# A change to a kernel

A Trainium2 kernel in Tile for eight cores. Each change is traced through the code before it is run; then its result is given, and at the end why.

## The inputs

From the reference program:

~~~python
D_MODEL = 1024
BATCH = 1
SEQ = 512
DEPTH = 1
N_HEADS = 8
HEAD_DIM = 64
N_KV_GROUPS = 2
HEADS_PER_GROUP = N_HEADS // N_KV_GROUPS
ATTN_WIDTH = N_HEADS * HEAD_DIM
KV_WIDTH = N_KV_GROUPS * HEAD_DIM
CMP_BLOCK = 32
CMP_STRIDE = 16
CMP_HIDDEN = 128
SEL_BLOCK = 64
SEL_TOP = 16
WINDOW = 512
Q_CHUNK = 64
FORCE_BONUS = 1.0e4
NEG_INF = -1.0e30
CONV_CH = 512
CONV_WIDTH = 31
FFN_DIM = 2816
FFN_CONV_WIDTH = 3
NORM_EPS = 1e-6
IN_SIZES = (ATTN_WIDTH, KV_WIDTH, KV_WIDTH, KV_WIDTH, KV_WIDTH, KV_WIDTH, KV_WIDTH,
            3 * N_HEADS, 2 * CONV_CH, 2 * D_MODEL)
N_IN = sum(IN_SIZES)
kernel_name = "hybrid_nsa_conformer_convffn"
_drawn_inputs = setup_float32
def setup_float32(seed: int = 0) -> dict:
    key = jax.random.key(0)
    keys = jax.random.split(key, 32)
    counter = [0]
    f32 = jnp.float32
    def nxt():
        k = keys[counter[0]]
        counter[0] += 1
        return k
    def dense(shape, fan_in):
        return jax.random.normal(nxt(), shape, f32) * fan_in ** -0.5
    def gain(shape):
        return 1.0 + 0.05 * jax.random.normal(nxt(), shape, f32)
    def small(shape, scale=0.02):
        return scale * jax.random.normal(nxt(), shape, f32)
    L = DEPTH
    return {
        "x": jax.random.normal(nxt(), (BATCH, SEQ, D_MODEL), f32),
        "norm1_g": gain((L, D_MODEL)),
        "w_in": dense((L, D_MODEL, N_IN), D_MODEL),
        "cmp_pe_k": small((L, CMP_BLOCK, HEAD_DIM), 0.1),
        "cmp_pe_v": small((L, CMP_BLOCK, HEAD_DIM), 0.1),
        "cmp_k_w1": dense((L, CMP_BLOCK * HEAD_DIM, CMP_HIDDEN), CMP_BLOCK * HEAD_DIM),
        "cmp_k_w2": dense((L, CMP_HIDDEN, HEAD_DIM), CMP_HIDDEN),
        "cmp_v_w1": dense((L, CMP_BLOCK * HEAD_DIM, CMP_HIDDEN), CMP_BLOCK * HEAD_DIM),
        "cmp_v_w2": dense((L, CMP_HIDDEN, HEAD_DIM), CMP_HIDDEN),
        "w_attn_br": dense((L, ATTN_WIDTH, D_MODEL), ATTN_WIDTH),
        "conv_dw_w": dense((L, CONV_WIDTH, CONV_CH), CONV_WIDTH),
        "conv_dw_b": small((L, CONV_CH)),
        "conv_ln_g": gain((L, CONV_CH)),
        "conv_ln_b": small((L, CONV_CH)),
        "w_conv_br": dense((L, CONV_CH, D_MODEL), CONV_CH),
        "w_out": dense((L, D_MODEL, D_MODEL), D_MODEL),
        "norm2_g": gain((L, D_MODEL)),
        "ffn_w_up": dense((L, D_MODEL, 2 * FFN_DIM), D_MODEL),
        "ffn_dw_w": dense((L, FFN_CONV_WIDTH, 2 * FFN_DIM), FFN_CONV_WIDTH),
        "ffn_dw_b": small((L, 2 * FFN_DIM)),
        "ffn_w_down": dense((L, FFN_DIM, D_MODEL), FFN_DIM),
        "final_g": gain((D_MODEL,)),
    }
def setup_float32(seed=0):
    import zlib
    import numpy as np
    out = dict(_drawn_inputs(seed))
    spreads = {}
    factors = {'cmp_pe_k': 42.055,
     'cmp_pe_v': 3.037,
     'conv_dw_b': 3.883,
     'conv_ln_g': 2.867,
     'conv_ln_b': 8.0,
     'ffn_dw_b': 4.175,
     'cmp_k_w1': 2.701}
    for name, (base, spread) in spreads.items():
        noise = np.random.default_rng([zlib.crc32(name.encode()), seed]).standard_normal(out[name].shape)
        drawn = base * np.exp(spread * noise) if base else spread * noise
        out[name] = __import__('jax').numpy.asarray(drawn.astype(out[name].dtype))
    for name, factor in factors.items():
        out[name] = (out[name] * factor).astype(out[name].dtype)
    return out
def setup_inputs():
    return {k: jnp.asarray(v).astype(jnp.bfloat16) for k, v in setup_float32(0).items()}
~~~

## The kernel

This version passes the check below. Parts that the changes do not touch are left out, as marked.

~~~python
import numpy as np
import concourse.bass as bass
from concourse import mybir
from concourse.masks import make_identity
BF = mybir.dt.bfloat16
F32 = mybir.dt.float32
ACT = mybir.ActivationFunctionType
ALU = mybir.AluOpType
AX = mybir.AxisListType
GROUPS = [list(range(8))]
EPS = 1e-6
NEG = -1.0e30
def input_shard_spec():
    return {}
def kernel(tc, ins, outs):
    nc = tc.nc
    V, S, P, T = nc.vector, nc.scalar, nc.gpsimd, nc.tensor
    pid = nc.sync.partition_id()
    pidv = nc.vector.partition_id()
    grp = pid // 4
    lq = pid % 4
    x = ins["x"][0]
# ... lines 23 to 25 left out
    SYNC = mybir.DependencyInfo(mybir.DependencyClass.Sync, mybir.DependencyReason.DATA)
    with tc.sbuf_pool(name="c", bufs=1) as cp, tc.sbuf_pool(name="wk", bufs=3) as wk, \
         tc.psum_pool(name="ps", bufs=1) as pp:
        def mm_ps(shape, name, tag="mm", bufs=4):
            return pp.tile(shape, F32, name=name, tag=tag, bufs=bufs)
        def tr_ps(shape, name, dt=BF):
            return pp.tile(shape, dt, name=name, tag="tr", bufs=2)
        def sb(shape, name, dt=BF):
            return cp.tile(shape, dt, name=name)
        def w2k(shape, name, dt=F32):
            return wk.tile(shape, dt, name=name, tag="w2k", bufs=8)
        def ld(out, in_, after=None):
            i = nc.sync.dma_start(out=out, in_=in_)
            if after is not None:
                tc.add_manual_dep(i.ins, after.ins.name, SYNC, reason="keep the DMA queue short")
            return i
        zT = sb([128, 8, 64], "zT")
        oR = sb([128, 8, 64], "oR")
        gR = sb([128, 8, 2, 64], "gR")
# ... lines 45 to 49 left out
        with tc.collective(replica_groups=GROUPS,
                           shared_outs=[zT[0:64], oR[0:64], gR[:], hidR[:], h2T[0][:], h2T[1][:], r2B[:]] + [d[:] for d in dnR] + [fin[:]],
                           sems=12) as cc, tc.manual_schedule():
            sem = list(cc.sems)
            def xchg(dst, src, **kw):
                s = sem.pop(0)
                inc = cc.remote_dma_broadcast_einops(dst, src, remote_sem=s, **kw)
                cc.wait_inc(s, inc, acquire=[dst])
            xr = [wk.tile([128, 1024], BF, name=f"xr{i}", tag="xr", bufs=4) for i in range(4)]
# ... lines 59 to 63 left out
            w_gm = sb([128, 8, 256], "w_gm")
            g8 = sb([8, 128], "g8")
            slope = sb([128, 1], "slope", F32)
# ... lines 67 to 70 left out
            vec = sb([24, 128], "vec")
            fw = sb([8, 352], "fw")
            x_own = sb([64, 1024], "x_own")
            w_cb = sb([128, 4, 1024], "w_cb")
            w_at = sb([128, 4, 1024], "w_at")
            w_ot = sb([128, 8, 1024], "w_ot")
# ... lines 77 to 108 left out
            ld(w_gm[:], w_in[:, :, bass.ds(pid * 256 + 2328, 256)])
            def ld_rows(t, nm, i, after=None):
                ld(t[:, 2 * i:2 * i + 2, :], ins[nm][0].rearrange("(k p) n -> p k n", p=128)[:, 2 * i:2 * i + 2, :], after)
            def ld_up(i, after):
                for av in range(2):
                    ld(w_up[:, 2 * i:2 * i + 2, av, :],
                       ins["ffn_w_up"][0].rearrange("(k p) n -> p k n", p=128)[:, 2 * i:2 * i + 2, bass.ds(pid * 352 + 2816 * av, 352)], after)
# ... lines 116 to 122 left out
            ident = sb([128, 128], "ident")
# ... lines 124 to 138 left out
            po = pp.tile([64, 512], F32, name="ps_o", tag="acc", bufs=1)
# ... lines 140 to 150 left out
            master = sb([128, 512], "master", F32)
            r1 = sb([128, 4], "r1", F32)
            r1h = sb([128, 4], "r1h", F32)
            r1B = sb([128, 512], "r1B", F32)
            psr = pp.tile([128, 512], F32, name="ps_r", tag="u", bufs=1)
            def warm(n):
                for _ in range(n):
                    T.matmul(po[:], lhsT=wz[:, 0:64], rhs=wz[:], start=False, stop=False)
            def xtile(i):
                ps = tr_ps([128, 8, 128], "ps_xt")
                for k in range(8):
                    T.transpose(ps[:, k, :], xr[i][:, 128 * k:128 * k + 128], ident[:])
                V.tensor_tensor(hT[:, :, 128 * i:128 * i + 128], ps[:], g1T[:].unsqueeze(2).broadcast_to([128, 8, 128]), ALU.mult)
            def xscale(i):
                junk = w2k([128, 1024], "junk", BF)
                ss = sb([128, 1], f"ss{i}", F32)
                S.activation(junk[:], xr[i][:], ACT.Square, accum_out=ss[:])
                m = sb([128, 1], f"m1{i}", F32)
                P.tensor_scalar(m[:], ss[:], 1.0 / 1024, EPS, ALU.mult, ALU.add)
                P.tensor_tensor(r1[:, i:i + 1], m[:], nhalf[:, 0:1], ALU.pow)
                d = sb([128, 128], f"d1{i}", F32)
                P.tensor_scalar(d[:], ident[:], r1[:, i:i + 1], None, ALU.mult)
                return d
            def xbcast(i, d):
                T.matmul(psr[:, 128 * i:128 * i + 128], lhsT=ones32[:], rhs=d[:], start=True, stop=True)
            def proj(w, sl):
                n = sl.stop - sl.start
                ps = mm_ps([128, n], "ps_p")
                for k in range(8):
                    T.matmul(ps[:], lhsT=w(k), rhs=hT[:, k, sl], start=(k == 0), stop=(k == 7))
                return ps
            def pv(h):
                ps = mm_ps([128, 2, 131], "ps_v")
                for kt in range(2):
                    for k in range(8):
                        T.matmul(ps[:, kt, :], lhsT=hT[:, k, 256 * h + 128 * kt:256 * h + 128 * kt + 128], rhs=w_v[:, k, :], start=(k == 0), stop=(k == 7))
                for kt in range(2):
                    i = 2 * h + kt
                    S.activation(vR[:, i, :], ps[:, kt, 0:128], ACT.Copy, scale=r1[:, i:i + 1])
                    S.activation(gt[:, i, :], ps[:, kt, 128:131], ACT.Tanh, scale=r1h[:, i:i + 1])
            lc = lambda k: w_c[:, k, :, :].rearrange("p u c -> p (u c)")
            lqq = lambda k: w_q[:, k, :, :].rearrange("p u c -> p (u c)")
            lb = lambda k: w_b[:, k, :, :].rearrange("p u c -> p (u c)")
            lcv = lambda k: w_cv[:, k, :, :].rearrange("p u c -> p (u c)")
            H = [slice(0, 256), slice(256, 512)]
            FULL = slice(0, 512)
# ... lines 197 to 199 left out
            def attn_a(i):
                n = 128 * (i + 1)
                pss = []
                for b in range(2):
                    ps = mm_ps([128, 512], "ps_s")
                    T.matmul(ps[:, 0:n], lhsT=qd[64 * b:64 * b + 64, 128 * i:128 * i + 128], rhs=ksw[64 * b:64 * b + 64, 0:n], start=True, stop=True)
                    pss.append(ps)
                for b in range(2):
                    sneg = w2k([128, 512], "sneg")
                    nmx = wk.tile([128, 1], F32, name="nmx", bufs=8)
                    V.tensor_tensor_reduce(out=sneg[:, 0:n], in0=pss[b][:, 0:n], in1=master[:, 512 - n:512], scale=-1.0, scalar=3.0e38,
                                           op0=ALU.add, op1=ALU.min, accum_out=nmx[:])
                    pr = wk.tile([128, 512], BF, name="pr", bufs=6)
                    S.activation(pr[:, 0:n], sneg[:, 0:n], ACT.Exp, bias=nmx[:], scale=-1.0, accum_out=den[:, i, b:b + 1])
                    prs[i, b] = pr
            def attn_b(i):
                n = 128 * (i + 1)
                V.reciprocal(co[:, i, :], den[:, i, :])
                V.scalar_tensor_tensor(co[:, i, :], gt[:, i, 1:3], 1.0, co[:, i, :], ALU.add, ALU.mult)
                prT = []
                for b in range(2):
                    pq = wk.tile([128, 512], BF, name="pq", bufs=2)
                    V.tensor_scalar(pq[:, 0:n], prs[i, b][:, 0:n], co[:, i, b:b + 1], None, ALU.mult)
                    pst = tr_ps([128, 4, 128], "ps_pt")
                    for kt in range(i + 1):
                        T.transpose(pst[:, kt, :], pq[:, 128 * kt:128 * kt + 128], ident[:])
                    t = wk.tile([128, 4, 128], BF, name="prT", bufs=4)
                    if b == 0:
                        V.tensor_copy(t[:, 0:i + 1, :], pst[:, 0:i + 1, :])
                    else:
                        S.activation(t[:, 0:i + 1, :], pst[:, 0:i + 1, :], ACT.Copy)
                    prT.append(t)
                return prT
            def attn_c(i, prT):
                for b in range(2):
                    for kt in range(i + 1):
                        T.matmul(po[:, 128 * i:128 * i + 128], lhsT=vR[:, kt, 64 * b:64 * b + 64], rhs=prT[b][:, kt, :], start=False, stop=False)
            xtile(0)
            d0 = xscale(0)
            xtile(1)
            d1 = xscale(1)
            warm(1)
            xtile(2)
            d2 = xscale(2)
            S.activation(w_q[:, :, 1, :], w_q[:, :, 0, :], ACT.Copy)
            xbcast(0, d0)
            psc0 = proj(lc, H[0])
            xtile(3)
            xbcast(1, d1)
            S.activation(r1B[:, 0:256], psr[:, 0:256], ACT.Copy)
            d3 = xscale(3)
            V.tensor_tensor(ksw[:, H[0]], psc0[:], r1B[:, H[0]], ALU.mult)
            V.tensor_scalar(master[:], dist[:], slope[:], None, ALU.mult)
            P.affine_select(master[:], master[:], pattern=[[-1, 512]], base=384, channel_multiplier=1, compare_op=ALU.is_ge, fill=NEG)
            psq0 = proj(lqq, H[0])
            V.scalar_tensor_tensor(qd[:, H[0]], psq0[:], 0.125, r1B[:, H[0]], ALU.mult, ALU.mult)
            P.tensor_scalar(r1h[:], r1[:], 0.5, None, ALU.mult)
            P.tensor_copy(cw[:, 64:128], cw[:, 0:64])
            psc1 = proj(lc, H[1])
            attn_a(0)
            xbcast(2, d2)
            xbcast(3, d3)
            S.activation(r1B[:, 256:512], psr[:, 256:512], ACT.Copy)
            V.tensor_tensor(ksw[:, H[1]], psc1[:], r1B[:, H[1]], ALU.mult)
            psq1 = proj(lqq, H[1])
            attn_a(1)
            V.scalar_tensor_tensor(qd[:, H[1]], psq1[:], 0.125, r1B[:, H[1]], ALU.mult, ALU.mult)
            ps = tr_ps([128, 32], "ps_cw")
            T.transpose(ps[:], cw[:], ident[0:32, 0:32])
            cwT = sb([128, 32], "cwT", F32)
            V.tensor_copy(cwT[:], ps[:])
            id2 = sb([128, 64], "id2")
            for hh in range(2):
                P.tensor_scalar(id2[64 * hh:64 * hh + 64, :], ident[64 * hh:64 * hh + 64, 64 * hh:64 * hh + 64], 0.5, None, ALU.mult)
            for hh in range(2):
                n = 16 - hh
                P.tensor_tensor(dg[64 * hh:64 * hh + 64, 0:n, :], id2[64 * hh:64 * hh + 64, :].unsqueeze(1).broadcast_to([64, n, 64]),
                                cwT[64 * hh:64 * hh + 64, hh:31:2].unsqueeze(2).broadcast_to([64, n, 64]), ALU.mult)
            pv(0)
            pscv = proj(lcv, FULL)
            prT0 = attn_b(0)
            ps = tr_ps([128, 8], "ps_pe")
            T.transpose(ps[:], pe8[:], ident[0:8, 0:8])
            peT = sb([128, 8], "peT", F32)
            S.activation(peT[:], ps[:], ACT.Copy)
            prT1 = attn_b(1)
            ag = w2k([128, 512], "ag")
            V.tensor_tensor(ag[:], pscv[:], r1B[:], ALU.mult)
            thc = w2k([64, 512], "thc")
            S.activation(thc[:], ag[64:128, :], ACT.Tanh, scale=0.5)
            attn_a(2)
            V.scalar_tensor_tensor(z2[0:64, 30:542], thc[:], 1.0, ag[0:64, :], ALU.add, ALU.mult)
            V.tensor_copy(z2[64:128, 29:541], z2[0:64, 30:542])
            psb = proj(lb, FULL)
            V.tensor_tensor(kcv[:, 0:512], psb[:], r1B[:], ALU.mult)
            blk = sb([128, 8, 31], "blk")
            V.tensor_tensor(blk[:], kcv[:, bass.ds((pidv % 4) * 8, 496)].rearrange("p (n l) -> p l n", l=16)[:, 0:8, :],
                            peT[:].unsqueeze(2).broadcast_to([128, 8, 31]), ALU.add)
            pv(1)
            attn_c(0, prT0)
            attn_c(1, prT1)
            psh = [tr_ps([128, 31], "ps_h", F32) for i in range(2)]
            for l in range(8):
                for i in range(2):
# ... lines 304 to 306 left out
            hidev = V.tensor_copy(hidO[:, 1, :], psh[1][:])
            xchg(hidR[:], hidO[:].rearrange("p i n -> p (i n)"), repeat="R p n -> S p R n")
            ld_rows(w_ot, "w_out", 0, hidev)
            ld_rows(w_ot, "w_out", 1, hidev)
            attn_a(3)
            psd = mm_ps([128, 256], "ps_dw")
            for i in range(16):
                for h in range(2):
                    T.matmul(psd[64 * h:64 * h + 64, :], lhsT=dg[:, i, :], rhs=z2[:, 256 * h + 2 * i:256 * h + 2 * i + 256], start=(i == 0), stop=(i == 15))
            prT2 = attn_b(2)
            zO = sb([64, 512], "zO")
            for h in range(2):
                zev = S.activation(zO[:, 256 * h:256 * h + 256], psd[64 * h:64 * h + 64, :], ACT.Identity, bias=cwT[64 * h:64 * h + 64, 31:32])
            xchg(zT[0:64], zO[:], rearrange="R p (S f) -> S p R f")
            ld_rows(w_ot, "w_out", 2, zev)
            prT3 = attn_b(3)
            attn_c(2, prT2)
            attn_c(3, prT3)
            psg0 = proj(lambda k: w_gm[:, k, 0:128], FULL)
            distc = sb([128, 4, 31], "distc", F32)
            P.iota(distc[:], [[-128, 4], [16, 31]], base=31, channel_multiplier=-1, allow_small_or_imprecise_dtypes=True)
            mskc = sb([128, 4, 31], "mskc", F32)
            P.tensor_scalar(mskc[:], distc[:], 0.0, NEG, ALU.is_gt, ALU.mult)
            validc = sb([128, 4, 31], "validc", F32)
            P.tensor_scalar(validc[:], distc[:], 0.0, None, ALU.is_le)
            biasc = sb([128, 4, 31], "biasc", F32)
            V.scalar_tensor_tensor(biasc[:], distc[:], slope[:], mskc[:], ALU.mult, ALU.add)
            ps = tr_ps([128, 24], "ps_vec")
            T.transpose(ps[:], vec[:], ident[0:24, 0:24])
            vecT = sb([128, 24], "vecT", F32)
            S.activation(vecT[:], ps[:], ACT.Copy)
            g2T, gfT = vecT[:, 0:8], vecT[:, 8:16]
            lnT = sb([128, 8], "lnT", F32)
            P.tensor_scalar(lnT[:], vecT[:, 16:24], 0.5, None, ALU.mult)
            ps = tr_ps([128, 3, 8], "ps_fw")
            for i in range(3):
                m = 128 if i < 2 else 96
                T.transpose(ps[0:m, i, :], fw[:, 128 * i:128 * i + m], ident[0:8, 0:8])
            fwT = sb([128, 3, 8], "fwT", F32)
            S.activation(fwT[:, 0:2, :], ps[:, 0:2, :], ACT.Copy)
            S.activation(fwT[0:96, 2, :], ps[0:96, 2, :], ACT.Copy)
            fdg = sb([128, 3, 3, 128], "fdg")
            for t in range(3):
                m = 128 if t == 0 else 96
                i, av = (3 + t) // 2, (3 + t) % 2
                P.tensor_tensor(fdg[0:m, t, :, 0:m], ident[0:m, 0:m].unsqueeze(1).broadcast_to([m, 3, m]),
                                fwT[0:m, i, 4 * av:4 * av + 3].unsqueeze(2).broadcast_to([m, 3, m]), ALU.mult)
            hid = sb([128, 62], "hid", F32)
            V.tensor_reduce(hid[:], hidR[:, bass.ds((pidv // 4) * 4, 4), :].rearrange("p r n -> p n r"), AX.X, ALU.add)
            t1 = sb([128, 62], "t1", F32)
            V.tensor_tensor(t1[:], hid[:], hid[:], ALU.mult)
            V.tensor_scalar(t1[:], t1[:], 0.044715, 1.0, ALU.mult, ALU.add)
            V.tensor_tensor(t1[:], t1[:], hid[:], ALU.mult)
            S.activation(t1[:], t1[:], ACT.Tanh, scale=0.7978845608028654)
            ge = sb([128, 2, 31], "ge")
            V.scalar_tensor_tensor(ge[:].rearrange("p i n -> p (i n)"), t1[:], 1.0, hid[:], ALU.add, ALU.mult)
            psk = mm_ps([64, 31], "ps_kc")
            T.matmul(psk[:], lhsT=w2[:, 0, :], rhs=ge[:, 0, :], start=True, stop=True)
            kcT = sb([64, 31], "kcT")
            V.tensor_scalar(kcT[:], psk[:], 0.5, None, ALU.mult)
            psv = mm_ps([31, 64], "ps_vc")
            T.matmul(psv[:], lhsT=ge[:, 1, :], rhs=w2[:, 1, :], start=True, stop=True)
            vc = sb([31, 64], "vc")
            S.activation(vc[:], psv[:], ACT.Copy, scale=0.5)
            pssc = mm_ps([128, 4, 31], "ps_sc")
            for i in range(4):
                T.matmul(pssc[:, i, :], lhsT=qd[0:64, 128 * i:128 * i + 128], rhs=kcT[:], start=True, stop=True)
            V.tensor_copy(zT[64:128, 0:8:2, :], zT[0:64, 1:8:2, :])
            zz = zT[:, 0:8:2, :]
            psm = mm_ps([128, 64], "ps_mu")
            for i in range(4):
                T.matmul(psm[:], lhsT=ones[:], rhs=zT[:, 2 * i, :], start=(i == 0), stop=(i == 3))
            sc = sb([128, 4, 31], "sc", F32)
            V.tensor_tensor(sc[:], pssc[:], biasc[:], ALU.add)
            zc = sb([128, 4, 64], "zc", F32)
            V.scalar_tensor_tensor(zc[:], psm[:].unsqueeze(1).broadcast_to([128, 4, 64]), -1.0 / 512, zz, ALU.mult, ALU.add)
            mc = sb([128, 4], "mc", F32)
            V.tensor_reduce(mc[:], sc[:], AX.X, ALU.max)
            zq = sb([128, 4, 64], "zq")
            S.activation(zq[:], zc[:], ACT.Square)
            V.tensor_tensor(sc[:], sc[:], mc[:].unsqueeze(2).broadcast_to([128, 4, 31]), ALU.subtract)
            S.activation(sc[:], sc[:], ACT.Exp)
            psvr = mm_ps([64, 1], "ps_var")
            for i in range(4):
                T.matmul(psvr[:], lhsT=zq[:, i, :], rhs=ones[:, 0:1], start=(i == 0), stop=(i == 3))
            rv = sb([64, 1], "rv", F32)
            V.tensor_scalar(rv[:], psvr[:], 1.0 / 512, EPS, ALU.mult, ALU.add)
            rvr = sb([64, 1], "rvr", F32)
            P.tensor_tensor(rvr[:], rv[:], nhalf[0:64, 0:1], ALU.pow)
            pc = sb([128, 4, 31], "pc")
            V.tensor_tensor(pc[:], sc[:], validc[:], ALU.mult)
            denc = sb([128, 4], "denc", F32)
            V.tensor_reduce(denc[:], pc[:], AX.X, ALU.add)
            V.tensor_scalar(denc[:], denc[:], 1e-30, None, ALU.max)
            coc = sb([128, 4], "coc", F32)
            V.reciprocal(coc[:], denc[:])
            V.scalar_tensor_tensor(coc[:], gt[:, :, 0], 1.0, coc[:], ALU.add, ALU.mult)
            pcs = sb([128, 4, 31], "pcs")
            V.tensor_tensor(pcs[:], pc[:], coc[:].unsqueeze(2).broadcast_to([128, 4, 31]), ALU.mult)
            psct = tr_ps([31, 4, 128], "ps_ct")
            for i in range(4):
                T.transpose(psct[:, i, :], pcs[:, i, :], ident[:])
            def bcast_rows(r, name):
                d = sb([64, 64], name + "_d", F32)
                V.tensor_scalar(d[:], ident[0:64, 0:64], r, None, ALU.mult)
                pb = mm_ps([128, 64], name + "_ps")
                T.matmul(pb[:], lhsT=ones32[0:64, :], rhs=d[:], start=True, stop=True)
                return pb
            pcT = sb([31, 512], "pcT")
            V.tensor_copy(pcT[:], psct[:].rearrange("p i q -> p (i q)"))
            T.matmul(po[:], lhsT=vc[:], rhs=pcT[:], start=False, stop=True)
            oS = sb([64, 512], "oS")
            pb = bcast_rows(rvr[:], "lnb")
            oev = S.activation(oS[:], po[:], ACT.Copy, scale=0.5)
            xchg(oR[0:64], oS[:], rearrange="R p (S f) -> S p R f")
            ld_rows(w_ot, "w_out", 3, oev)
            for i in range(4):
                ld_up(i, oev)
            psg1 = proj(lambda k: w_gm[:, k, 128:256], FULL)
            V.tensor_tensor(zc[:], zc[:], pb[:].unsqueeze(1).broadcast_to([128, 4, 64]), ALU.mult)
            for i in range(4):
                V.tensor_scalar(zc[:, i, :], zc[:, i, :], lnT[:, i:i + 1], lnT[:, 4 + i:5 + i], ALU.mult, ALU.add)
            tz = sb([128, 4, 64], "tz", F32)
            S.activation(tz[:], zc[:], ACT.Tanh)
            gO = sb([128, 2, 512], "gO")
            gtmp = [w2k([128, 512], f"gtmp{j}") for j in range(2)]
            V.tensor_tensor(gtmp[0][:], psg0[:], r1B[:], ALU.mult)
            S.activation(gO[:, 0, :], gtmp[0][:], ACT.Tanh, scale=0.5)
            zs = sb([128, 4, 64], "zs")
            V.scalar_tensor_tensor(zs[:], tz[:], 1.0, zc[:], ALU.add, ALU.mult)
            V.tensor_tensor(gtmp[1][:], psg1[:], r1B[:], ALU.mult)
            S.activation(gO[:, 1, :], gtmp[1][:], ACT.Tanh, scale=0.5)
            xchg(gR[:], gO[:], rearrange="R p j (S f) -> S p R j f")
            dummy = sb([1, 4], "dummy", F32)
            S.activation(dummy[:], nhalf[0:1, :], ACT.Silu)
            ps = tr_ps([128, 8, 64], "ps_xt2")
            for k in range(8):
                T.transpose(ps[:, k, :], x_own[:, 128 * k:128 * k + 128], ident[0:64, 0:64])
            xT = sb([128, 8, 64], "xT", F32)
            S.activation(xT[:], ps[:], ACT.Copy)
            V.tensor_copy(oR[64:128, 0:8:2, :], oR[0:64, 1:8:2, :])
            gRf = gR[:].rearrange("p r j f -> p (r j) f")
            psyc = mm_ps([128, 8, 64], "ps_yc")
            for n in range(8):
                for i in range(4):
                    T.matmul(psyc[:, n, :], lhsT=w_cb[:, i, 128 * n:128 * n + 128], rhs=zs[:, i, :], start=(i == 0), stop=(i == 3))
            psya = mm_ps([128, 8, 64], "ps_ya")
            mT = sb([128, 8, 64], "mT")
            ma = sb([128, 8, 64], "ma", F32)
            mb = sb([128, 8, 64], "mb", F32)
            V.scalar_tensor_tensor(mb[:], gRf[:, 8:16, :], 1.0, psyc[:], ALU.add, ALU.mult)
            for hf in range(2):
                sl = slice(4 * hf, 4 * hf + 4)
                for n in range(4 * hf, 4 * hf + 4):
                    for i in range(4):
# ... lines 462 to 464 left out
            psw = pp.tile([128, 512], F32, name="ps_warm", tag="u", bufs=1)
            def warm2(n):
                for _ in range(n):
                    T.matmul(psw[:], lhsT=wz[:, 0:128], rhs=wz[:], start=True, stop=True)
# ... lines 469 to 488 left out
            pus = [pp.tile([128, 512], F32, name="ps_u", tag="mm", bufs=4) for t in range(4)] + \
                  [pp.tile([128, 512], F32, name="ps_u4", tag="u", bufs=1), pp.tile([128, 512], F32, name="ps_u5", tag="acc", bufs=1)]
            acts = [sb([128, 512], f"act{i}") for i in range(3)]
            us = {}
            pcs_ = {}
            def up(t, hf):
                i, av = tiles[t]
                m = 128 if i < 2 else 96
                for k in range(4):
                    T.matmul(pus[t][0:m, :], lhsT=w_up[:, 4 * hf + k, av, 128 * i:128 * i + m], rhs=h2T[hf][:, k, :, :].rearrange("p r f -> p (r f)"),
                             start=(hf == 0 and k == 0), stop=(hf == 1 and k == 3))
# ... lines 500 to 510 left out
            V.tensor_copy(r2O[:], pb[:])
            xchg(r2B[:], r2O[:], repeat="R p f -> S p R f")
            r2f = r2B[:].rearrange("p r f -> p (r f)")
            up(2, 0)
            up(3, 0)
            def scale(t):
                m = 128 if t < 4 else 96
                u = wk.tile([128, 512], BF, name="u_ffn", bufs=4)
                V.tensor_tensor(u[0:m, :], pus[t][0:m, :], r2f[0:m, :], ALU.mult)
                us[t] = u
            def conv_pe(t):
                m = 128 if t < 4 else 96
                pc = tr_ps([128, 512], "ps_c3", F32)
                for j in (2, 1, 0):
                    sh = 2 - j
                    T.matmul(pc[0:m, sh:512], lhsT=fdg[0:m, t - 3, j, 0:m], rhs=us[t][0:m, 0:512 - sh], start=(j == 2), stop=(j == 0))
                pcs_[t] = pc
            def conv_dve(t):
                i, av = tiles[t]
                fwc = fwT[:, i, 4 * av:4 * av + 4]
                y = w2k([128, 512], "y_ffn")
                S.activation(y[:], us[t][:], ACT.Identity, bias=fwc[:, 3:4], scale=fwc[:, 2:3])
                V.scalar_tensor_tensor(y[:, 1:], us[t][:, 0:511], fwc[:, 1:2], y[:, 1:], ALU.mult, ALU.add)
                V.scalar_tensor_tensor(y[:, 2:], us[t][:, 0:510], fwc[:, 0:1], y[:, 2:], ALU.mult, ALU.add)
                pcs_[t] = y
            def gate(i):
                m = 128 if i < 2 else 96
                sl = w2k([128, 512], "sl")
                if i < 2:
                    S.activation(sl[:], pcs_[2 * i][:], ACT.Silu)
                else:
                    S.activation(sl[0:m, :], pcs_[4][0:m, :], ACT.Silu, bias=fwT[0:m, 2, 3:4])
                if i < 1:
                    V.tensor_tensor(acts[i][:], sl[:], pcs_[2 * i + 1][:], ALU.mult)
                else:
                    V.scalar_tensor_tensor(acts[i][0:m, :], pcs_[2 * i + 1][0:m, :], fwT[0:m, i, 7:8], sl[0:m, :], ALU.add, ALU.mult)
            up(0, 1)
            scale(0)
            up(1, 1)
            scale(1)
            conv_dve(0)
            up(2, 1)
            scale(2)
            up(3, 1)
            scale(3)
            conv_dve(1)
            up(4, 0)
            up(4, 1)
            conv_pe(3)
            gate(0)
            conv_dve(2)
            scale(4)
            gate(1)
            up(5, 0)
            up(5, 1)
            scale(5)
            def down(pd, n, i):
                m = 128 if i < 2 else 96
                T.matmul(pd[:], lhsT=w_dn[0:m, i, 128 * n:128 * n + 128], rhs=acts[i][0:m, :], start=(i == 0), stop=(i == 2))
            x2 = sb([128, 8, 64], "x2", F32)
            x2g = sb([128, 8, 64], "x2g")
            sq3 = sb([128, 8, 64], "sq3")
            dnO = [wk.tile([128, 2, 512], BF, name=f"dnO{i}", tag="xr", bufs=4) for i in range(4)]
            pds = [mm_ps([128, 512], "ps_d") for n in range(4)] + [pp.tile([128, 512], F32, name="ps_d4", tag="u", bufs=1)]
            for n in range(3):
                down(pds[n], n, 0)
            conv_pe(4)
            for n in range(3, 5):
                down(pds[n], n, 0)
            conv_pe(5)
            gate(2)
            pds.append(pp.tile([128, 512], F32, name="ps_d5", tag="acc", bufs=1))
            down(pds[5], 5, 0)
# ... lines 584 to 625 left out
~~~

## The check

Each version is built for the chip and then run in the instruction-level simulator with its race detector on. The run must end, and the outputs must be finite and agree with the reference within bounds. A version can fail by a data race, a semaphore race, a deadlock, NaN or inf, wrong values, a read of memory that it has not written, or a refusal by the build. The simulator fills memory that was never written with NaN and refuses most reads of bytes that still belong to an earlier tile. Tile gives a tile its slot at its first write; tiles of one tag take their slots in the order in which the code first writes them, while other ready work may be reordered; a deadlock over slots is found when the kernel is built. The race detector takes semaphore waits and drains, with what follows from them, as order. Queue order serves between TensorE's matmuls and transposes, except in the row-tile case below; on another engine it does not order a compute instruction's write after an earlier compute instruction's read, whatever the distance. It also counts as data races, when nothing orders them, two engines on one PSUM bank and 32-partition quadrant, reads included; two matmuls from different row tiles of one tiling mode into one bank and quadrant; and two Pool instructions in which different Q7 cores both read or both write the same 16 partitions, the cores being counted from each operand's start partition. A wait on an engine's compute instruction covers its earlier compute instructions. Most reads of SBUF or PSUM bytes last written under another tensor's name are refused, padding included.

## Change 1, to the kernel above

~~~diff
--- before.py
+++ after.py
@@ -173,14 +173,14 @@
                 return d
             def xbcast(i, d):
                 T.matmul(psr[:, 128 * i:128 * i + 128], lhsT=ones32[:], rhs=d[:], start=True, stop=True)
-            def proj(w, sl):
+            def proj(w, sl, tag="mm", bufs=4):
                 n = sl.stop - sl.start
-                ps = mm_ps([128, n], "ps_p")
+                ps = mm_ps([128, n], "ps_p", tag, bufs)
                 for k in range(8):
                     T.matmul(ps[:], lhsT=w(k), rhs=hT[:, k, sl], start=(k == 0), stop=(k == 7))
                 return ps
-            def pv(h):
-                ps = mm_ps([128, 2, 131], "ps_v")
+            def pv(h, tag="mm"):
+                ps = mm_ps([128, 2, 131], "ps_v", tag, 1 if tag == "u" else 4)
                 for kt in range(2):
                     for k in range(8):
                         T.matmul(ps[:, kt, :], lhsT=hT[:, k, 256 * h + 128 * kt:256 * h + 128 * kt + 128], rhs=w_v[:, k, :], start=(k == 0), stop=(k == 7))
@@ -223,7 +223,7 @@
                     pst = tr_ps([128, 4, 128], "ps_pt")
                     for kt in range(i + 1):
                         T.transpose(pst[:, kt, :], pq[:, 128 * kt:128 * kt + 128], ident[:])
-                    t = wk.tile([128, 4, 128], BF, name="prT", bufs=4)
+                    t = wk.tile([128, 4, 128], BF, name="prT", bufs=8)
                     if b == 0:
                         V.tensor_copy(t[:, 0:i + 1, :], pst[:, 0:i + 1, :])
                     else:
@@ -242,24 +242,24 @@
             xtile(2)
             d2 = xscale(2)
             S.activation(w_q[:, :, 1, :], w_q[:, :, 0, :], ACT.Copy)
+            V.tensor_scalar(master[:], dist[:], slope[:], None, ALU.mult)
+            P.affine_select(master[:], master[:], pattern=[[-1, 512]], base=384, channel_multiplier=1, compare_op=ALU.is_ge, fill=NEG)
             xbcast(0, d0)
             psc0 = proj(lc, H[0])
             xtile(3)
+            d3 = xscale(3)
             xbcast(1, d1)
             S.activation(r1B[:, 0:256], psr[:, 0:256], ACT.Copy)
-            d3 = xscale(3)
             V.tensor_tensor(ksw[:, H[0]], psc0[:], r1B[:, H[0]], ALU.mult)
-            V.tensor_scalar(master[:], dist[:], slope[:], None, ALU.mult)
-            P.affine_select(master[:], master[:], pattern=[[-1, 512]], base=384, channel_multiplier=1, compare_op=ALU.is_ge, fill=NEG)
             psq0 = proj(lqq, H[0])
             V.scalar_tensor_tensor(qd[:, H[0]], psq0[:], 0.125, r1B[:, H[0]], ALU.mult, ALU.mult)
             P.tensor_scalar(r1h[:], r1[:], 0.5, None, ALU.mult)
             P.tensor_copy(cw[:, 64:128], cw[:, 0:64])
             psc1 = proj(lc, H[1])
-            attn_a(0)
             xbcast(2, d2)
             xbcast(3, d3)
             S.activation(r1B[:, 256:512], psr[:, 256:512], ACT.Copy)
+            attn_a(0)
             V.tensor_tensor(ksw[:, H[1]], psc1[:], r1B[:, H[1]], ALU.mult)
             psq1 = proj(lqq, H[1])
             attn_a(1)
@@ -268,6 +268,8 @@
             T.transpose(ps[:], cw[:], ident[0:32, 0:32])
             cwT = sb([128, 32], "cwT", F32)
             V.tensor_copy(cwT[:], ps[:])
+            pv(0, "u")
+            pscv = proj(lcv, FULL)
             id2 = sb([128, 64], "id2")
             for hh in range(2):
                 P.tensor_scalar(id2[64 * hh:64 * hh + 64, :], ident[64 * hh:64 * hh + 64, 64 * hh:64 * hh + 64], 0.5, None, ALU.mult)
@@ -275,29 +277,26 @@
                 n = 16 - hh
                 P.tensor_tensor(dg[64 * hh:64 * hh + 64, 0:n, :], id2[64 * hh:64 * hh + 64, :].unsqueeze(1).broadcast_to([64, n, 64]),
                                 cwT[64 * hh:64 * hh + 64, hh:31:2].unsqueeze(2).broadcast_to([64, n, 64]), ALU.mult)
-            pv(0)
-            pscv = proj(lcv, FULL)
-            prT0 = attn_b(0)
             ps = tr_ps([128, 8], "ps_pe")
             T.transpose(ps[:], pe8[:], ident[0:8, 0:8])
             peT = sb([128, 8], "peT", F32)
             S.activation(peT[:], ps[:], ACT.Copy)
-            prT1 = attn_b(1)
+            prT0 = attn_b(0)
             ag = w2k([128, 512], "ag")
             V.tensor_tensor(ag[:], pscv[:], r1B[:], ALU.mult)
             thc = w2k([64, 512], "thc")
             S.activation(thc[:], ag[64:128, :], ACT.Tanh, scale=0.5)
             attn_a(2)
+            psb = proj(lb, FULL, "u", 1)
             V.scalar_tensor_tensor(z2[0:64, 30:542], thc[:], 1.0, ag[0:64, :], ALU.add, ALU.mult)
             V.tensor_copy(z2[64:128, 29:541], z2[0:64, 30:542])
-            psb = proj(lb, FULL)
+            prT1 = attn_b(1)
             V.tensor_tensor(kcv[:, 0:512], psb[:], r1B[:], ALU.mult)
             blk = sb([128, 8, 31], "blk")
             V.tensor_tensor(blk[:], kcv[:, bass.ds((pidv % 4) * 8, 496)].rearrange("p (n l) -> p l n", l=16)[:, 0:8, :],
                             peT[:].unsqueeze(2).broadcast_to([128, 8, 31]), ALU.add)
+            attn_a(3)
             pv(1)
-            attn_c(0, prT0)
-            attn_c(1, prT1)
             psh = [tr_ps([128, 31], "ps_h", F32) for i in range(2)]
             for l in range(8):
                 for i in range(2):
@@ -308,49 +307,25 @@
             xchg(hidR[:], hidO[:].rearrange("p i n -> p (i n)"), repeat="R p n -> S p R n")
             ld_rows(w_ot, "w_out", 0, hidev)
             ld_rows(w_ot, "w_out", 1, hidev)
-            attn_a(3)
             psd = mm_ps([128, 256], "ps_dw")
             for i in range(16):
                 for h in range(2):
                     T.matmul(psd[64 * h:64 * h + 64, :], lhsT=dg[:, i, :], rhs=z2[:, 256 * h + 2 * i:256 * h + 2 * i + 256], start=(i == 0), stop=(i == 15))
-            prT2 = attn_b(2)
             zO = sb([64, 512], "zO")
-            for h in range(2):
-                zev = S.activation(zO[:, 256 * h:256 * h + 256], psd[64 * h:64 * h + 64, :], ACT.Identity, bias=cwT[64 * h:64 * h + 64, 31:32])
+            S.activation(zO[:, 0:256], psd[0:64, :], ACT.Identity, bias=cwT[0:64, 31:32])
+            zev = V.tensor_scalar(zO[:, 256:512], psd[64:128, :], cwT[64:128, 31:32], None, ALU.add)
             xchg(zT[0:64], zO[:], rearrange="R p (S f) -> S p R f")
             ld_rows(w_ot, "w_out", 2, zev)
-            prT3 = attn_b(3)
-            attn_c(2, prT2)
-            attn_c(3, prT3)
-            psg0 = proj(lambda k: w_gm[:, k, 0:128], FULL)
+            prT2 = attn_b(2)
+            attn_c(0, prT0)
+            attn_c(1, prT1)
+            psg0 = proj(lambda k: w_gm[:, k, 0:128], FULL, "u", 1)
             distc = sb([128, 4, 31], "distc", F32)
             P.iota(distc[:], [[-128, 4], [16, 31]], base=31, channel_multiplier=-1, allow_small_or_imprecise_dtypes=True)
             mskc = sb([128, 4, 31], "mskc", F32)
             P.tensor_scalar(mskc[:], distc[:], 0.0, NEG, ALU.is_gt, ALU.mult)
             validc = sb([128, 4, 31], "validc", F32)
             P.tensor_scalar(validc[:], distc[:], 0.0, None, ALU.is_le)
-            biasc = sb([128, 4, 31], "biasc", F32)
-            V.scalar_tensor_tensor(biasc[:], distc[:], slope[:], mskc[:], ALU.mult, ALU.add)
-            ps = tr_ps([128, 24], "ps_vec")
-            T.transpose(ps[:], vec[:], ident[0:24, 0:24])
-            vecT = sb([128, 24], "vecT", F32)
-            S.activation(vecT[:], ps[:], ACT.Copy)
-            g2T, gfT = vecT[:, 0:8], vecT[:, 8:16]
-            lnT = sb([128, 8], "lnT", F32)
-            P.tensor_scalar(lnT[:], vecT[:, 16:24], 0.5, None, ALU.mult)
-            ps = tr_ps([128, 3, 8], "ps_fw")
-            for i in range(3):
-                m = 128 if i < 2 else 96
-                T.transpose(ps[0:m, i, :], fw[:, 128 * i:128 * i + m], ident[0:8, 0:8])
-            fwT = sb([128, 3, 8], "fwT", F32)
-            S.activation(fwT[:, 0:2, :], ps[:, 0:2, :], ACT.Copy)
-            S.activation(fwT[0:96, 2, :], ps[0:96, 2, :], ACT.Copy)
-            fdg = sb([128, 3, 3, 128], "fdg")
-            for t in range(3):
-                m = 128 if t == 0 else 96
-                i, av = (3 + t) // 2, (3 + t) % 2
-                P.tensor_tensor(fdg[0:m, t, :, 0:m], ident[0:m, 0:m].unsqueeze(1).broadcast_to([m, 3, m]),
-                                fwT[0:m, i, 4 * av:4 * av + 3].unsqueeze(2).broadcast_to([m, 3, m]), ALU.mult)
             hid = sb([128, 62], "hid", F32)
             V.tensor_reduce(hid[:], hidR[:, bass.ds((pidv // 4) * 4, 4), :].rearrange("p r n -> p n r"), AX.X, ALU.add)
             t1 = sb([128, 62], "t1", F32)
@@ -358,8 +333,12 @@
             V.tensor_scalar(t1[:], t1[:], 0.044715, 1.0, ALU.mult, ALU.add)
             V.tensor_tensor(t1[:], t1[:], hid[:], ALU.mult)
             S.activation(t1[:], t1[:], ACT.Tanh, scale=0.7978845608028654)
+            prT3 = attn_b(3)
+            biasc = sb([128, 4, 31], "biasc", F32)
+            V.scalar_tensor_tensor(biasc[:], distc[:], slope[:], mskc[:], ALU.mult, ALU.add)
             ge = sb([128, 2, 31], "ge")
             V.scalar_tensor_tensor(ge[:].rearrange("p i n -> p (i n)"), t1[:], 1.0, hid[:], ALU.add, ALU.mult)
+            attn_c(2, prT2)
             psk = mm_ps([64, 31], "ps_kc")
             T.matmul(psk[:], lhsT=w2[:, 0, :], rhs=ge[:, 0, :], start=True, stop=True)
             kcT = sb([64, 31], "kcT")
@@ -368,35 +347,41 @@
             T.matmul(psv[:], lhsT=ge[:, 1, :], rhs=w2[:, 1, :], start=True, stop=True)
             vc = sb([31, 64], "vc")
             S.activation(vc[:], psv[:], ACT.Copy, scale=0.5)
+            V.tensor_copy(zT[64:128, 0:8:2, :], zT[0:64, 1:8:2, :])
+            zz = zT[:, 0:8:2, :]
             pssc = mm_ps([128, 4, 31], "ps_sc")
             for i in range(4):
                 T.matmul(pssc[:, i, :], lhsT=qd[0:64, 128 * i:128 * i + 128], rhs=kcT[:], start=True, stop=True)
-            V.tensor_copy(zT[64:128, 0:8:2, :], zT[0:64, 1:8:2, :])
-            zz = zT[:, 0:8:2, :]
             psm = mm_ps([128, 64], "ps_mu")
             for i in range(4):
                 T.matmul(psm[:], lhsT=ones[:], rhs=zT[:, 2 * i, :], start=(i == 0), stop=(i == 3))
+            attn_c(3, prT3)
             sc = sb([128, 4, 31], "sc", F32)
             V.tensor_tensor(sc[:], pssc[:], biasc[:], ALU.add)
             zc = sb([128, 4, 64], "zc", F32)
             V.scalar_tensor_tensor(zc[:], psm[:].unsqueeze(1).broadcast_to([128, 4, 64]), -1.0 / 512, zz, ALU.mult, ALU.add)
+            psg1 = proj(lambda k: w_gm[:, k, 128:256], FULL)
             mc = sb([128, 4], "mc", F32)
             V.tensor_reduce(mc[:], sc[:], AX.X, ALU.max)
             zq = sb([128, 4, 64], "zq")
             S.activation(zq[:], zc[:], ACT.Square)
             V.tensor_tensor(sc[:], sc[:], mc[:].unsqueeze(2).broadcast_to([128, 4, 31]), ALU.subtract)
             S.activation(sc[:], sc[:], ACT.Exp)
+            gO = sb([128, 2, 512], "gO")
+            gtmp = [w2k([128, 512], f"gtmp{j}") for j in range(2)]
+            V.tensor_tensor(gtmp[0][:], psg0[:], r1B[:], ALU.mult)
+            S.activation(gO[:, 0, :], gtmp[0][:], ACT.Tanh, scale=0.5)
             psvr = mm_ps([64, 1], "ps_var")
             for i in range(4):
                 T.matmul(psvr[:], lhsT=zq[:, i, :], rhs=ones[:, 0:1], start=(i == 0), stop=(i == 3))
+            pc = sb([128, 4, 31], "pc")
+            V.tensor_tensor(pc[:], sc[:], validc[:], ALU.mult)
+            denc = sb([128, 4], "denc", F32)
+            V.tensor_reduce(denc[:], pc[:], AX.X, ALU.add)
             rv = sb([64, 1], "rv", F32)
             V.tensor_scalar(rv[:], psvr[:], 1.0 / 512, EPS, ALU.mult, ALU.add)
             rvr = sb([64, 1], "rvr", F32)
             P.tensor_tensor(rvr[:], rv[:], nhalf[0:64, 0:1], ALU.pow)
-            pc = sb([128, 4, 31], "pc")
-            V.tensor_tensor(pc[:], sc[:], validc[:], ALU.mult)
-            denc = sb([128, 4], "denc", F32)
-            V.tensor_reduce(denc[:], pc[:], AX.X, ALU.add)
             V.tensor_scalar(denc[:], denc[:], 1e-30, None, ALU.max)
             coc = sb([128, 4], "coc", F32)
             V.reciprocal(coc[:], denc[:])
@@ -417,33 +402,47 @@
             T.matmul(po[:], lhsT=vc[:], rhs=pcT[:], start=False, stop=True)
             oS = sb([64, 512], "oS")
             pb = bcast_rows(rvr[:], "lnb")
-            oev = S.activation(oS[:], po[:], ACT.Copy, scale=0.5)
+            S.activation(oS[:, 0:256], po[:, 0:256], ACT.Copy, scale=0.5)
+            oev = V.tensor_scalar(oS[:, 256:512], po[:, 256:512], 0.5, None, ALU.mult)
             xchg(oR[0:64], oS[:], rearrange="R p (S f) -> S p R f")
-            ld_rows(w_ot, "w_out", 3, oev)
+            V.tensor_tensor(gtmp[1][:], psg1[:], r1B[:], ALU.mult)
+            gev = S.activation(gO[:, 1, :], gtmp[1][:], ACT.Tanh, scale=0.5)
+            xchg(gR[:], gO[:], rearrange="R p j (S f) -> S p R j f")
+            ld_rows(w_ot, "w_out", 3, gev)
             for i in range(4):
-                ld_up(i, oev)
-            psg1 = proj(lambda k: w_gm[:, k, 128:256], FULL)
+                ld_up(i, gev)
+            ps = tr_ps([128, 24], "ps_vec")
+            T.transpose(ps[:], vec[:], ident[0:24, 0:24])
+            vecT = sb([128, 24], "vecT", F32)
+            V.tensor_copy(vecT[:], ps[:])
+            g2T, gfT = vecT[:, 0:8], vecT[:, 8:16]
+            lnT = sb([128, 8], "lnT", F32)
+            V.tensor_scalar(lnT[:], vecT[:, 16:24], 0.5, None, ALU.mult)
+            ps = tr_ps([128, 8, 64], "ps_xt2")
+            for k in range(8):
+                T.transpose(ps[:, k, :], x_own[:, 128 * k:128 * k + 128], ident[0:64, 0:64])
+            xT = sb([128, 8, 64], "xT", F32)
+            S.activation(xT[:], ps[:], ACT.Copy)
             V.tensor_tensor(zc[:], zc[:], pb[:].unsqueeze(1).broadcast_to([128, 4, 64]), ALU.mult)
             for i in range(4):
                 V.tensor_scalar(zc[:, i, :], zc[:, i, :], lnT[:, i:i + 1], lnT[:, 4 + i:5 + i], ALU.mult, ALU.add)
             tz = sb([128, 4, 64], "tz", F32)
             S.activation(tz[:], zc[:], ACT.Tanh)
-            gO = sb([128, 2, 512], "gO")
-            gtmp = [w2k([128, 512], f"gtmp{j}") for j in range(2)]
-            V.tensor_tensor(gtmp[0][:], psg0[:], r1B[:], ALU.mult)
-            S.activation(gO[:, 0, :], gtmp[0][:], ACT.Tanh, scale=0.5)
             zs = sb([128, 4, 64], "zs")
             V.scalar_tensor_tensor(zs[:], tz[:], 1.0, zc[:], ALU.add, ALU.mult)
-            V.tensor_tensor(gtmp[1][:], psg1[:], r1B[:], ALU.mult)
-            S.activation(gO[:, 1, :], gtmp[1][:], ACT.Tanh, scale=0.5)
-            xchg(gR[:], gO[:], rearrange="R p j (S f) -> S p R j f")
             dummy = sb([1, 4], "dummy", F32)
             S.activation(dummy[:], nhalf[0:1, :], ACT.Silu)
-            ps = tr_ps([128, 8, 64], "ps_xt2")
-            for k in range(8):
-                T.transpose(ps[:, k, :], x_own[:, 128 * k:128 * k + 128], ident[0:64, 0:64])
-            xT = sb([128, 8, 64], "xT", F32)
-            S.activation(xT[:], ps[:], ACT.Copy)
+            ps = tr_ps([128, 3, 8], "ps_fw")
+            for i in range(3):
+                m = 128 if i < 2 else 96
+                T.transpose(ps[0:m, i, :], fw[:, 128 * i:128 * i + m], ident[0:8, 0:8])
+            fwT = sb([128, 3, 8], "fwT", F32)
+            S.activation(fwT[:, 0:2, :], ps[:, 0:2, :], ACT.Copy)
+            S.activation(fwT[0:96, 2, :], ps[0:96, 2, :], ACT.Copy)
+            fdg = sb([128, 2, 3, 96], "fdg")
+            for av in range(2):
+                P.tensor_tensor(fdg[0:96, av, :, :], ident[0:96, 0:96].unsqueeze(1).broadcast_to([96, 3, 96]),
+                                fwT[0:96, 2, 4 * av:4 * av + 3].unsqueeze(2).broadcast_to([96, 3, 96]), ALU.mult)
             V.tensor_copy(oR[64:128, 0:8:2, :], oR[0:64, 1:8:2, :])
             gRf = gR[:].rearrange("p r j f -> p (r j) f")
             psyc = mm_ps([128, 8, 64], "ps_yc")
@@ -519,11 +518,10 @@
                 V.tensor_tensor(u[0:m, :], pus[t][0:m, :], r2f[0:m, :], ALU.mult)
                 us[t] = u
             def conv_pe(t):
-                m = 128 if t < 4 else 96
                 pc = tr_ps([128, 512], "ps_c3", F32)
                 for j in (2, 1, 0):
                     sh = 2 - j
-                    T.matmul(pc[0:m, sh:512], lhsT=fdg[0:m, t - 3, j, 0:m], rhs=us[t][0:m, 0:512 - sh], start=(j == 2), stop=(j == 0))
+                    T.matmul(pc[0:96, sh:512], lhsT=fdg[0:96, t - 4, j, :], rhs=us[t][0:96, 0:512 - sh], start=(j == 2), stop=(j == 0))
                 pcs_[t] = pc
             def conv_dve(t):
                 i, av = tiles[t]
@@ -540,7 +538,7 @@
                     S.activation(sl[:], pcs_[2 * i][:], ACT.Silu)
                 else:
                     S.activation(sl[0:m, :], pcs_[4][0:m, :], ACT.Silu, bias=fwT[0:m, 2, 3:4])
-                if i < 1:
+                if i < 2:
                     V.tensor_tensor(acts[i][:], sl[:], pcs_[2 * i + 1][:], ALU.mult)
                 else:
                     V.scalar_tensor_tensor(acts[i][0:m, :], pcs_[2 * i + 1][0:m, :], fwT[0:m, i, 7:8], sl[0:m, :], ALU.add, ALU.mult)
@@ -556,14 +554,14 @@
             conv_dve(1)
             up(4, 0)
             up(4, 1)
-            conv_pe(3)
+            conv_dve(2)
             gate(0)
-            conv_dve(2)
             scale(4)
-            gate(1)
             up(5, 0)
             up(5, 1)
+            conv_dve(3)
             scale(5)
+            gate(1)
             def down(pd, n, i):
                 m = 128 if i < 2 else 96
                 T.matmul(pd[:], lhsT=w_dn[0:m, i, 128 * n:128 * n + 128], rhs=acts[i][0:m, :], start=(i == 0), stop=(i == 2))
~~~

### Trace

1. Hunks in order.
 - `proj` and `pv` take a tag, so PSUM tag "u" (one bank) now holds pv(0), `psb` and `psg0`.
 - `prT` goes from bufs 4 to 8.
 - `master`, `d3` and `attn_a(0)` move.
 - pv(0) and `pscv` rise above `id2`/`dg`. attn_b(1), attn_a(3) and the attn_c calls shift.
 - The second half of `zO` goes to Vector. `biasc`, `vecT`, `lnT`, `fwT` and `fdg` move.
 - `psg1` and the `gO` work come earlier, and half of `oS` goes to Vector.
 - The `gR` exchange follows `oR` at once, and the loads wait on `gev`.
 - `fdg` shrinks to [128,2,3,96], and tile 3 of the FFN convolution uses `conv_dve`.

2. Tag "u", one slot. Does a first write come ahead of the last read of its predecessor?
 - `psr`: last read `S.activation(r1B[:, 256:512], psr[:, 256:512]...)`, which precedes pv(0,"u").
 - pv(0): four Scalar reads inside `pv`; `psb` is written after attn_a(2).
 - `psb`: read by `V.tensor_tensor(kcv[:, 0:512], psb[:]...)`; `psg0` is written after attn_c(1).
 - `psg0`: read into `gtmp[0]`; `ps_warm` and `ps_u4` come much later.
 pv(0) takes 2*131*4 = 1048 B, inside one 2 KiB bank. Each holder is read earlier in code order than its successor's write, so no slot cycle forms.

3. Tag "mm", four slots. First trip: psc0, psq0, psc1 and ps_s(0,b0) fill four. ps_s(0,b1) is the fifth and needs psc0, whose read `V.tensor_tensor(ksw[:, H[0]], psc0[:]...)` stands earlier. psq1 needs psq0, read into `qd`. The pair of attn_a(1) needs ps_s(0,b0) and ps_s(0,b1), both read inside attn_a(0) before. Middle: pscv is read into `ag` before attn_a(2). attn_a(3), pv(1) and psd follow with their predecessors consumed. Late: psk and psv are read, pssc and psm are both read before `psg1`. Then psg1, psvr and the "lnb" bank are at most three live. At psyc only pb could remain, and it has been read into `zc`. Four slots suffice.

4. Tag "tr", two slots. `psh` takes both: are the transposes of attn_b(1) drained by then? Its two `ps_pt` are copied to `t` by Vector and Scalar inside attn_b(1), before. attn_b(2) follows the `hidO` copies. ps_vec, ps_xt2 and ps_fw are each read at once. Closed.

5. SBUF rotations. `pr`, bufs 6: a0, a1, b0, a2, b1, a3 gives 4 live, then 2+2 = 4 and a3 again 4. `pq` is consumed within its call. `prT`: eight tiles in all for eight buffers, with at most eight before a release. `u_ffn`, bufs 4: scale(4) needs us[0], read by conv_dve(0) earlier; scale(5) needs us[1], read by conv_dve(1). `w2k`, bufs 8: y0 to y3 and three `sl` make seven. Growth is 4*1024 - (2304 - 1152) = 2944 B per partition; the total cannot be formed from the printed lines.

6. Are moved values written before their reads? attn_a(0) reads `master`, now written earlier by Vector then Pool. attn_a(1) reads qd columns 128:256, from psq0. attn_a(2) and attn_a(3) read the H[1] half, written before. attn_b(0) and attn_b(1) read `gt` rows 0 and 1 from pv(0). attn_b(2) reads row 2, and pv(1) stands above it. attn_c(2) and attn_c(3) need vR tiles 2 and 3, also from pv(1). `lnT` comes from `vecT` and precedes its use on `zc`. `biasc` precedes `sc`. `gO` plane 0 and plane 1 are both written before `xchg(gR[:], gO[:]...)`. The order of popped semaphores stays hidR, zT, oR, gR on every core.

7. `zO` split: Scalar reads psd[0:64], Vector psd[64:128]. These are quadrants 0-1 against 2-3 of one bank, which may be accessed together by the Trainium skill's PSUM page. `cwT[64:128, 31:32]` starts at 64 as its input does; there is one tensor input, in PSUM, and the bf16 output lands in SBUF at partition 0. The `is_A` clause of the Vector page needs two SBUF tensor inputs, so it does not apply. The disjoint column halves of `zO` are both read by the exchange, so both writers are its dependencies.

8. `oS` split: Scalar reads `po[:, 0:256]` and Vector reads `po[:, 256:512]`. The columns are disjoint, but a [64,512] fp32 tile is one bank and both readers cover quadrants 0 and 1. Would the two reads collide? The skill's PSUM page counts read against read as a collision. The readers name the same PSUM tensor, and Tile's bank tracker serializes any same-bank pair of two engines within a tensor, so a wait is generated between them. No critical section surrounds them. The cost is lost overlap, not a race. The exchange depends on both halves.

9. `psr`: xbcast(1) has `start=True` after xbcast(0). It clears bits and not data, and no column accumulates, so columns 0:128 survive. xbcast(2) against the Scalar read of columns 0:256 is a same-tensor pair, ordered as in step 8.

10. Row tiles: attn_a puts rows 0-63 and 64-127 into separate `ps_s` tiles. Reused banks pass through a Vector read, which orders the next matmul. `po` gets full-height attn_c matmuls and then the 31-row `vc` one, in an unchanged sequence. All have `start=False`, so the later position of attn_c(3) keeps the sum. The opening of `po` lies in left-out lines that the change does not touch.

11. Pool neighbours: affine_select now precedes d3, and all those operands start at partition 0. `lnT` leaves Pool for Vector. `rvr` and `fdg[0:96]` start at 0, so core k serves the same partitions. The id2, dg, iota sequence keeps its order, and cwT still gates dg.

12. FFN: does tile 3 keep its bias? Old `fdg` index 0 used i = 1, av = 1, and `gate(1)` added `fwT[..., 7:8]`. `conv_dve(3)` takes `fwc = fwT[:, 1, 4:8]` and adds `fwc[:, 3:4]`, the same column. `if i < 2` then multiplies without adding again. Tiles 4 and 5 index `t - 4` = 0, 1, filled from i = 2, av = 0, 1. The old indices 1 and 2 gave (3+1)//2 = 2, av 0 and (3+2)//2 = 2, av 1, a match. fwT[96:128, 2] is unwritten, and every read of plane 2 stops at 96. gate(1) comes after conv_dve(3), and acts[1] is first needed after the printed downs.

13. `ld_rows(w_ot, "w_out", 3, gev)` and `ld_up` wait on a Scalar instruction that depends on psg1, which does not depend on those weights. No cycle arises.

14. Weighing: no place leads to a certain fault. The riskiest new access is the pair of reads on the bank of `po`, closed by the same-tensor bank serialization. The unsummed 2944 B of SBUF is the remaining doubt. The forecast is that the check is passed.

Verdict before the run: it passes the check (chance of passing: 85 in 100).

### Result

The version passed the check.

## Why change 1 passed

A near version deadlocked:

~~~text
concourse.bass_interp.DeadlockException: Deadlock detected!
Tile prT_595 (needed by I-596, InstTensorCopy from kernel.py::228) is waiting for a slot of tag 'prT' (without tag= or offset=, a tile's tag is its name) of pool 'wk' (bufs=4); all of that tag's slots are held by prT_432, prT_438, prT_476, prT_483.
If the tiles on a line above must be live at the same time, raise bufs= for their tag or give some of them another tag.
Core 0, ins I-598, InstTensorScalarPtr from kernel.py::222 deadlocked waiting for instruction I-596, InstTensorCopy from kernel.py::228 to start in instruction I-598
[cut]
~~~

From that version to this one:

~~~diff
--- before.py
+++ after.py
@@ -224,5 +224,5 @@
                     for kt in range(i + 1):
                         T.transpose(pst[:, kt, :], pq[:, 128 * kt:128 * kt + 128], ident[:])
-                    t = wk.tile([128, 4, 128], BF, name="prT", bufs=4)
+                    t = wk.tile([128, 4, 128], BF, name="prT", bufs=8)
                     if b == 0:
                         V.tensor_copy(t[:, 0:i + 1, :], pst[:, 0:i + 1, :])
~~~

The change delays the calls that free `prT` tiles. `attn_c(0, prT0)` and `attn_c(1, prT1)` now stand after `prT2 = attn_b(2)`. In code order the first writes of `prT` are two in each of `attn_b(0)`, `attn_b(1)` and `attn_b(2)`, so the fifth tile is written while all four earlier ones still await the `attn_c` matmuls that read them. Six are live there. After `attn_c(0)` and `attn_c(1)`, `attn_b(3)` brings the total to eight tiles in the whole kernel, so `name="prT", bufs=8` gives each its own slot and none has to wait.

The near version differs only in `bufs=4`. Its message says that `prT_595` waits while `prT_432, prT_438, prT_476, prT_483` hold all slots. The waiting instruction is an `InstTensorCopy`, the `b == 0` copy. With four tiles holding the slots it writes the fifth tile of the tag, which is the first of `attn_b(2)`. The message also names an `InstTensorScalarPtr` stuck behind it: the Vector instruction that makes the `pq` of `b == 1`. The TensorE transposes of `b == 1` need that `pq`, and the releasing `attn_c` matmuls stand behind those transposes in the TensorE order, so the slots never come free. In the passing kernel before the change, four slots were enough because `attn_c(0, prT0)` and `attn_c(1, prT1)` preceded `attn_b(2)`. The rule is Tile's slot rule from the check, confirmed by the message. The deadlock is found while building, so no program reaches a chip.

The trace in hindsight. Step 5 decided it: "eight tiles in all for eight buffers" is right, four calls of `attn_b` with two tiles each. The same step's "with at most eight before a release" is a loose bound: six are written before the first `attn_c`, and at most six live at once, since `attn_b(3)` follows `attn_c(0)` and `attn_c(1)`. Step 3's "psvr and the "lnb" bank are at most three live" holds: psg1, psvr, pb.

Step 14's "riskiest new access is the pair of reads on the bank of `po`" names a pair that Tile serializes; the near run shows the `prT` slots as the tight place.

The pass settles the SBUF total left open in steps 5 and 14. Step 10 rested partly on left-out lines, as it says for `po`.

To carry over. When calls that consume a pool's tiles are moved below later producers, count that tag's first writes in code order up to the first consumer and compare with its `bufs`.
